# How the tile context orders the whole layer kernel: scheduling mode in the host wrapper

A Trainium2 kernel in Tile, reviewed for correctness before it was run.

## The reference

~~~python
import jax, jax.numpy as jnp
from jax import lax
import numpy as np
D_MODEL = 1024
BATCH = 1
SEQ = 512
DEPTH = 1
GRID_W = 64
CTX_LEN = 256
HEAD_DIM = 64
ATTN_Q_HEADS = 8
ATTN_KV_HEADS = 2
ATTN_GROUP = ATTN_Q_HEADS // ATTN_KV_HEADS
WINDOW = 128
ATTN_BLOCK = 128
ROPE_BASE = 10000.0
DN_HEADS = 8
DN_HEAD_DIM = 64
CONV_W = 3
CHUNK = 64
N_DIR = 2
D_FF = 4 * D_MODEL
EPS = 1e-6
NEG_INF = -1e30
ATTN_WIDTH = ATTN_Q_HEADS * HEAD_DIM
KV_WIDTH = ATTN_KV_HEADS * HEAD_DIM
DN_WIDTH = DN_HEADS * DN_HEAD_DIM
IN_SPLITS = (ATTN_WIDTH, KV_WIDTH, KV_WIDTH, DN_WIDTH, DN_WIDTH, DN_WIDTH, DN_WIDTH,
             N_DIR * DN_HEADS, N_DIR * DN_HEADS, D_MODEL, D_MODEL)
IN_WIDTH = 4 * DN_WIDTH + ATTN_WIDTH + 2 * KV_WIDTH + 2 * N_DIR * DN_HEADS + 2 * D_MODEL
kernel_name = "hybrid_swa_gdn_dit_layer"
def rms_norm(x, g):
    xf = x.astype(jnp.float32)
    return xf * lax.rsqrt(jnp.mean(xf * xf, axis=-1, keepdims=True) + EPS) * g.astype(jnp.float32)
def l2_normalize(x):
    return x * lax.rsqrt(jnp.sum(x * x, axis=-1, keepdims=True) + EPS)
def split_cols(p):
    offsets = [int(o) for o in np.cumsum(IN_SPLITS)[:-1]]
    return jnp.split(p, offsets, axis=-1)
def axial_rope(x, row, col):
    half = HEAD_DIM // 2
    n_freq = half // 2
    freqs = ROPE_BASE ** (-jnp.arange(n_freq, dtype=jnp.float32) / n_freq)
    def rot(xh, pos):
        ang = pos.astype(jnp.float32)[:, None] * freqs
        cos = jnp.cos(ang)[None, :, None, :]
        sin = jnp.sin(ang)[None, :, None, :]
        x1, x2 = xh[..., :n_freq], xh[..., n_freq:]
        return jnp.concatenate([x1 * cos - x2 * sin, x1 * sin + x2 * cos], axis=-1)
    return jnp.concatenate([rot(x[..., :half], row), rot(x[..., half:], col)], axis=-1)
def centred_short_conv(x, w):
    pad = CONV_W // 2
    T = x.shape[1]
    xp = jnp.pad(x, ((0, 0), (pad, CONV_W - 1 - pad), (0, 0)))
    y = sum(xp[:, tap:tap + T] * w[tap] for tap in range(CONV_W))
    return jax.nn.silu(y)
def gated_delta_chunked(q, k, v, g_log, beta, s0):
    B, T, H, dk = q.shape
    n = T // CHUNK
    def chunks(a):
        return jnp.moveaxis(a.reshape((B, n, CHUNK, H) + a.shape[3:]), 3, 1)
    qc, kc, vc = chunks(q), chunks(k), chunks(v)
    gc, bc = chunks(g_log), chunks(beta)
    G = jnp.cumsum(gc, axis=-1)
    idx = jnp.arange(CHUNK)
    strict = idx[:, None] > idx[None, :]
    incl = idx[:, None] >= idx[None, :]
    diff = G[..., :, None] - G[..., None, :]
    dec_strict = jnp.where(strict, jnp.exp(jnp.where(strict, diff, 0.0)), 0.0)
    dec_incl = jnp.where(incl, jnp.exp(jnp.where(incl, diff, 0.0)), 0.0)
    kk = jnp.einsum('bhnid,bhnjd->bhnij', kc, kc)
    t_mat = jnp.eye(CHUNK, dtype=jnp.float32) + bc[..., :, None] * dec_strict * kk
    eG = jnp.exp(G)
    w_mat = lax.linalg.triangular_solve(t_mat, (bc * eG)[..., None] * kc, left_side=True, lower=True,
                                        unit_diagonal=True)
    u_v = lax.linalg.triangular_solve(t_mat, bc[..., None] * vc, left_side=True, lower=True,
                                      unit_diagonal=True)
    intra = dec_incl * jnp.einsum('bhnid,bhnjd->bhnij', qc, kc)
    q_dec = eG[..., None] * qc
    g_last = G[..., -1]
    k_tail = jnp.exp(g_last[..., None] - G)[..., None] * kc
    def step(S, xs):
        w_c, uv_c, qd_c, intra_c, kt_c, gl_c = xs
        u = uv_c - jnp.einsum('bhck,bhkv->bhcv', w_c, S)
        o = jnp.einsum('bhck,bhkv->bhcv', qd_c, S) + jnp.einsum('bhij,bhjv->bhiv', intra_c, u)
        S = jnp.exp(gl_c)[..., None, None] * S + jnp.einsum('bhck,bhcv->bhkv', kt_c, u)
        return S, o
    xs = tuple(jnp.moveaxis(a, 2, 0) for a in (w_mat, u_v, q_dec, intra, k_tail, g_last))
    s_final, o = lax.scan(step, s0, xs)
    o = jnp.transpose(o, (1, 0, 3, 2, 4)).reshape(B, T, H, v.shape[-1])
    return o, s_final
def bidir_delta(q, k, v, g, beta, s0_f, s0_b):
    o_f, s_f = gated_delta_chunked(q, k, v, g[:, :, 0], beta[:, :, 0], s0_f)
    flip = lambda a: jnp.flip(a, axis=1)
    o_b, s_b = gated_delta_chunked(flip(q), flip(k), flip(v), flip(g[:, :, 1]), flip(beta[:, :, 1]), s0_b)
    return o_f + flip(o_b), s_f, s_b
def window_ctx_attention(q, k, v, k_ctx, v_ctx, sink):
    B, S = q.shape[:2]
    L = k_ctx.shape[1]
    nb = S // ATTN_BLOCK
    qb = q.reshape(B, nb, ATTN_BLOCK, ATTN_KV_HEADS, ATTN_GROUP, HEAD_DIM)
    def band(a):
        ap = jnp.pad(a, ((0, 0), (ATTN_BLOCK, ATTN_BLOCK), (0, 0), (0, 0)))
        ap = ap.reshape(B, nb + 2, ATTN_BLOCK, ATTN_KV_HEADS, HEAD_DIM)
        return jnp.concatenate([ap[:, :-2], ap[:, 1:-1], ap[:, 2:]], axis=2)
    kb, vb = band(k), band(v)
    blk = jnp.arange(nb)[:, None, None]
    qpos = blk * ATTN_BLOCK + jnp.arange(ATTN_BLOCK)[None, :, None]
    kpos = (blk - 1) * ATTN_BLOCK + jnp.arange(3 * ATTN_BLOCK)[None, None, :]
    valid = (jnp.abs(qpos - kpos) <= WINDOW) & (kpos >= 0) & (kpos < S)
    scale = HEAD_DIM ** -0.5
    s_loc = jnp.einsum('bnqgrd,bnkgd->bngrqk', qb, kb) * scale
    s_loc = jnp.where(valid[None, :, None, None], s_loc, NEG_INF)
    s_ctx = jnp.einsum('bnqgrd,bkgd->bngrqk', qb, k_ctx) * scale
    s_sink = jnp.broadcast_to(sink.reshape(ATTN_KV_HEADS, ATTN_GROUP)[None, None, :, :, None, None],
                              s_loc.shape[:-1] + (1,))
    p = jax.nn.softmax(jnp.concatenate([s_loc, s_ctx, s_sink], axis=-1).astype(jnp.float32), axis=-1)
    n_loc = 3 * ATTN_BLOCK
    o = (jnp.einsum('bngrqk,bnkgd->bnqgrd', p[..., :n_loc], vb)
         + jnp.einsum('bngrqk,bkgd->bnqgrd', p[..., n_loc:n_loc + L], v_ctx))
    return o.reshape(B, S, ATTN_WIDTH)
def ctx_self_attention(q, k, v, sink):
    B, L = q.shape[:2]
    qg = q.reshape(B, L, ATTN_KV_HEADS, ATTN_GROUP, HEAD_DIM)
    s = jnp.einsum('bqgrd,bkgd->bgrqk', qg, k) * HEAD_DIM ** -0.5
    s_sink = jnp.broadcast_to(sink.reshape(ATTN_KV_HEADS, ATTN_GROUP)[None, :, :, None, None], s.shape[:-1] + (1,))
    p = jax.nn.softmax(jnp.concatenate([s, s_sink], axis=-1).astype(jnp.float32), axis=-1)
    o = jnp.einsum('bgrqk,bkgd->bqgrd', p[..., :L], v)
    return o.reshape(B, L, ATTN_WIDTH)
def trunk_layer(x, ctx, c, c_ctx, w_ada, b_ada, g_norm1, w_in, q_norm_g, k_norm_g, attn_sink, conv_w,
                a_log, dt_bias, dn_norm_g, w_br_attn, w_br_dn, w_out, g_norm2, w_mlp1, w_mlp2, update_ctx):
    B, S = x.shape[:2]
    L = ctx.shape[1]
    rows = S // GRID_W
    row = jnp.broadcast_to(jnp.arange(rows)[:, None], (rows, GRID_W)).reshape(-1)
    col = jnp.broadcast_to(jnp.arange(GRID_W)[None, :], (rows, GRID_W)).reshape(-1)
    mod = jax.nn.silu(c.astype(jnp.float32)) @ w_ada + b_ada
    mod_c = jax.nn.silu(c_ctx.astype(jnp.float32)) @ w_ada + b_ada
    sh1, sc1, gt1, sh2, sc2, gt2 = [m[:, None] for m in jnp.split(mod, 6, axis=-1)]
    csh1, csc1, cgt1, csh2, csc2, cgt2 = jnp.split(mod_c, 6, axis=-1)
    h = rms_norm(x, g_norm1) * (1.0 + sc1) + sh1
    hc = rms_norm(ctx, g_norm1) * (1.0 + csc1) + csh1
    aq, ak, av, dq, dk, dv, dz, da, db, ga, gd = split_cols(h @ w_in)
    caq, cak, cav, cdq, cdk, cdv, cdz, cda, cdb, cga, cgd = split_cols(hc @ w_in)
    def heads(a, n_heads):
        return a.reshape(a.shape[0], a.shape[1], n_heads, HEAD_DIM)
    q_a = axial_rope(rms_norm(heads(aq, ATTN_Q_HEADS), q_norm_g), row, col)
    k_a = axial_rope(rms_norm(heads(ak, ATTN_KV_HEADS), k_norm_g), row, col)
    v_a = heads(av, ATTN_KV_HEADS)
    k_ac = rms_norm(heads(cak, ATTN_KV_HEADS), k_norm_g)
    v_ac = heads(cav, ATTN_KV_HEADS)
    y_attn = window_ctx_attention(q_a, k_a, v_a, k_ac, v_ac, attn_sink)
    def dn_inputs(pq, pk, pv, pa, pb):
        qkv = centred_short_conv(jnp.concatenate([pq, pk, pv], axis=-1), conv_w)
        q_d, k_d, v_d = jnp.split(qkv, 3, axis=-1)
        q_d = l2_normalize(heads(q_d, DN_HEADS)) * DN_HEAD_DIM ** -0.5
        k_d = l2_normalize(heads(k_d, DN_HEADS))
        v_d = heads(v_d, DN_HEADS)
        T = pq.shape[1]
        beta = jax.nn.sigmoid(pb.reshape(pb.shape[0], T, N_DIR, DN_HEADS))
        g = -jnp.exp(a_log) * jax.nn.softplus(pa.reshape(pa.shape[0], T, N_DIR, DN_HEADS) + dt_bias)
        return q_d, k_d, v_d, g, beta
    s_zero = jnp.zeros((B, DN_HEADS, DN_HEAD_DIM, DN_HEAD_DIM), jnp.float32)
    o_dc, s_cf, s_cb = bidir_delta(*dn_inputs(cdq, cdk, cdv, cda, cdb), s_zero, s_zero)
    o_dl, _, _ = bidir_delta(*dn_inputs(dq, dk, dv, da, db), s_cf, s_cb)
    def merge(y_a, o_d, z, gate_a, gate_d):
        y_d = (rms_norm(o_d, dn_norm_g) * jax.nn.silu(heads(z, DN_HEADS))).reshape(z.shape)
        y = jax.nn.sigmoid(gate_a) * (y_a @ w_br_attn) + jax.nn.sigmoid(gate_d) * (y_d @ w_br_dn)
        return y @ w_out
    def mlp(s, shift, scale_m):
        hm = rms_norm(s, g_norm2) * (1.0 + scale_m) + shift
        return jnp.square(jax.nn.relu(hm @ w_mlp1)) @ w_mlp2
    x_new = x.astype(jnp.float32) + gt1 * merge(y_attn, o_dl, dz, ga, gd)
    x_new = x_new + gt2 * mlp(x_new, sh2, sc2)
    if update_ctx:
        q_ac = rms_norm(heads(caq, ATTN_Q_HEADS), q_norm_g)
        y_attn_c = ctx_self_attention(q_ac, k_ac, v_ac, attn_sink)
        ctx = ctx.astype(jnp.float32) + cgt1 * merge(y_attn_c, o_dc, cdz, cga, cgd)
        ctx = ctx + cgt2 * mlp(ctx, csh2, csc2)
    return x_new, ctx
def setup_inputs(seed: int = 0) -> dict:
    key = jax.random.key(seed)
    ks = jax.random.split(key, 24)
    f32 = jnp.float32
    nrm = lambda k, shape, s: jax.random.normal(k, shape, f32) * s
    dt = jnp.exp(jax.random.uniform(ks[12], (DEPTH, N_DIR, DN_HEADS), f32, np.log(1e-3), np.log(1e-1)))
    return {
        "x": nrm(ks[0], (BATCH, SEQ, D_MODEL), 1.0),
        "c": nrm(ks[1], (BATCH, D_MODEL), 1.0),
        "ctx": nrm(ks[2], (BATCH, CTX_LEN, D_MODEL), 1.0),
        "c_ctx": nrm(ks[3], (D_MODEL,), 1.0),
        "w_ada": nrm(ks[4], (DEPTH, D_MODEL, 6 * D_MODEL), 0.5 * D_MODEL ** -0.5),
        "b_ada": nrm(ks[5], (DEPTH, 6 * D_MODEL), 0.02),
        "g_norm1": 1.0 + nrm(ks[6], (DEPTH, D_MODEL), 0.1),
        "w_in": nrm(ks[7], (DEPTH, D_MODEL, IN_WIDTH), D_MODEL ** -0.5),
        "q_norm_g": 1.0 + nrm(ks[8], (DEPTH, HEAD_DIM), 0.1),
        "k_norm_g": 1.0 + nrm(ks[9], (DEPTH, HEAD_DIM), 0.1),
        "attn_sink": nrm(ks[10], (DEPTH, ATTN_Q_HEADS), 0.5),
        "conv_w": nrm(ks[11], (DEPTH, CONV_W, 3 * DN_WIDTH), CONV_W ** -0.5),
        "a_log": jnp.log(jax.random.uniform(ks[13], (DEPTH, N_DIR, DN_HEADS), f32, 1.0, 16.0)),
        "dt_bias": dt + jnp.log(-jnp.expm1(-dt)),
        "dn_norm_g": 1.0 + nrm(ks[14], (DEPTH, DN_HEAD_DIM), 0.1),
        "w_br_attn": nrm(ks[15], (DEPTH, ATTN_WIDTH, D_MODEL), ATTN_WIDTH ** -0.5),
        "w_br_dn": nrm(ks[16], (DEPTH, DN_WIDTH, D_MODEL), DN_WIDTH ** -0.5),
        "w_out": nrm(ks[17], (DEPTH, D_MODEL, D_MODEL), D_MODEL ** -0.5),
        "g_norm2": 1.0 + nrm(ks[18], (DEPTH, D_MODEL), 0.1),
        "w_mlp1": nrm(ks[19], (DEPTH, D_MODEL, D_FF), D_MODEL ** -0.5),
        "w_mlp2": nrm(ks[20], (DEPTH, D_FF, D_MODEL), D_FF ** -0.5),
    }
def reference(x, c, ctx, c_ctx, w_ada, b_ada, g_norm1, w_in, q_norm_g, k_norm_g, attn_sink, conv_w,
              a_log, dt_bias, dn_norm_g, w_br_attn, w_br_dn, w_out, g_norm2, w_mlp1, w_mlp2):
    out_dtype = x.dtype
    for layer in range(DEPTH):
        x, ctx = trunk_layer(x, ctx, c, c_ctx, w_ada[layer], b_ada[layer], g_norm1[layer], w_in[layer],
                             q_norm_g[layer], k_norm_g[layer], attn_sink[layer], conv_w[layer],
                             a_log[layer], dt_bias[layer], dn_norm_g[layer], w_br_attn[layer],
                             w_br_dn[layer], w_out[layer], g_norm2[layer], w_mlp1[layer], w_mlp2[layer],
                             update_ctx=layer < DEPTH - 1)
    return x.astype(out_dtype)
_drawn_inputs = setup_inputs
def setup_inputs(seed=0):
    import zlib
    import numpy as np
    out = dict(_drawn_inputs(seed))
    spreads = {}
    factors = {'ctx': 3.959,
     'g_norm1': 2.722,
     'q_norm_g': 8.0,
     'k_norm_g': 8.0,
     'attn_sink': 8.0,
     'dn_norm_g': 5.387}
    for name, (base, spread) in spreads.items():
        noise = np.random.default_rng([zlib.crc32(name.encode()), seed]).standard_normal(out[name].shape)
        drawn = base * np.exp(spread * noise) if base else spread * noise
        out[name] = __import__('jax').numpy.asarray(drawn.astype(out[name].dtype))
    for name, factor in factors.items():
        out[name] = (out[name] * factor).astype(out[name].dtype)
    return out
~~~

## The kernel before

This version passed the check below.

Parts that the change does not touch are left out, as marked.

~~~python
import numpy as np
from contextlib import ExitStack
import concourse.bass as bass
import concourse.tile as tile
from concourse import mybir
from concourse._compat import with_exitstack
F32 = mybir.dt.float32
F32R = mybir.dt.float32r
BF16 = mybir.dt.bfloat16
AF = mybir.ActivationFunctionType
ALU = mybir.AluOpType
AX = mybir.AxisListType
PSUM = bass.MemoryType.PSUM
NU = 167
NWR, NWS = 4, 2
FILL = 144, 28, 36, (8, 7, 3)
INV = 2, 12, 18, 0
QTS = 7, 5, 4, 7, 3, 6, 10, 7
CO = 1
LEAD = 0
ATT = 32
NHALF = 3
NONES = 36
AHEAD = 2
LATE = 1
HPAUSE = 2
FPAUSE, CPAUSE = 12, 12
NPL = ()
WEARLY = 0
ND1 = 3
NGD = 5
P = 128
D = 1024
KT = D // P
SEQ = 512
CTX = 256
TOK = SEQ + CTX
HD = 64
NH = 8
CH = 64
HC = CH // 2
NCC = CTX // CH
NCL = SEQ // CH
NC_ = NCC + NCL
WINDOW = 128
EPS = 1e-6
NEG = -1e30
SET_L, SET_E, SET_S = "natural_log_exp_and_others", "exp_and_others", "silu_and_others"
TABLES = {AF.Ln: [SET_L], AF.Exp: [SET_L, SET_E], AF.Tanh: [SET_E, SET_S], AF.Silu: [SET_S]}
T_AK, T_AV, T_AQ, T_AB = 0, 1, 2, 6
T_DK, T_DV, T_DQ, T_DZ = 7, 11, 15, 19
T_GA, T_GD = 23, 31
N_IN = 39
# ... lines 54 to 78 left out
def tile_layer(ctx: ExitStack, tc: tile.TileContext, I: dict, out: bass.AP, dbg=None):
    nc = tc.nc
    V, A, G, PE = nc.vector, nc.scalar, nc.gpsimd, nc.tensor
    base = -(-nc._sbuf_addr_for_side("left") // 32) * 32
    nc.alloc_sbuf_tensor("arena", [P, NU * 256], F32, side="left")
    const = ctx.enter_context(tc.tile_pool(name="const", bufs=1))
    sb = ctx.enter_context(tc.tile_pool(name="sb", bufs=1))
    ps = ctx.enter_context(tc.tile_pool(name="ps", bufs=1, space=PSUM))
# ... lines 87 to 91 left out
    psum = ps.tile([P, 8 * 512], F32, name="banks")
    banks = Arena(lambda o, n: psum[:, o:o + n], 512, 8)
    def small(shape, name, dt=F32, bufs=4, tag=None):
        return sb.tile(shape, dt, tag=tag or name, bufs=bufs, name=nm(name))
    alloc, bank = mem.get, lambda n=1: banks.get(n * 512)
    def cload(key, shape, dt=F32):
        t = const.tile(list(shape), F32, name=f"c_{key}")
# ... lines 99 to 108 left out
    def act(out_, in_, func, **kw):
        sets = TABLES.get(func)
        if sets and actg["set"] not in sets:
            head = A.preload_act_table_set(sets[0])
            for o in actg["ops"]:
                tc.add_manual_dep(head.ins, o.name, nosync, reason="table sets")
            actg.update(set=sets[0], head=head.ins, ops=[head.ins])
        r = A.activation(out_, in_, func, **kw)
        if sets:
            tc.add_manual_dep(r.ins, actg["head"].name, nosync, reason="table sets")
# ... lines 119 to 122 left out
    ones = const.tile([P, P], F32, name="ones")
    V.memset(ones, 1.0)
    epsc = const.tile([P, 1], F32, name="epsc")
    V.memset(epsc, EPS)
    epsc4 = const.tile([P, 1], F32, name="epsc4")
    V.memset(epsc4, 4 * EPS)
    onec = const.tile([P, 1], F32, name="onec")
# ... lines 130 to 135 left out
    qgs = const.tile([P, 1], F32, name="qgs")
# ... lines 137 to 144 left out
    nsink = const.tile([P, 8], F32, name="nsink")
# ... lines 146 to 157 left out
    bada1 = const.tile([P, KT], F32, name="bada1")
# ... lines 159 to 172 left out
    modA = const.tile([P, KT, 2], F32, name="modA")
    modS = const.tile([P, KT, 2], F32, name="modS")
# ... lines 175 to 186 left out
    def wload(src, n=KT, bufs=None):
        raw = sb.tile([P, KT, P], F32, tag="wr", bufs=NWR, name=nm("wr"))[:, :n]
# ... lines 189 to 191 left out
        else:
            hi, lo = (sb.tile([P, KT, P], F32, tag=t, bufs=NWS, name=nm(t))[:, :n] for t in ("wh", "wl"))
# ... lines 194 to 269 left out
    identb = const.tile([P, P], BF16, name="identb")
    V.tensor_copy(identb, ident)
    maskb = const.tile([P, 2, P], BF16, name="maskb")
# ... lines 273 to 315 left out
    def in_tile(ti, with_ctx):
        g = in_tile_steps(ti, with_ctx)
        while True:
            try:
                next(g)
            except StopIteration as e:
                return e.value
    def qk_norm(acc, n, gain, turn=False):
# ... lines 324 to 342 left out
    Q = [b.ap.rearrange("p (b j t) -> p b j t", b=4, j=4) for b in Qb]
    KH, KLo = [alloc(768, True), alloc(768, True)], [alloc(768, True), alloc(768, True)]
    VS = alloc(1536, True)
# ... lines 346 to 507 left out
    nega = const.tile([16, 1], F32, name="nega")
# ... lines 509 to 540 left out
    NM = NC_ * 4
# ... lines 542 to 549 left out
    gtok = const.tile([P, 2, NM], F32, name="gtok")
    btok = const.tile([P, 2, NM], F32, name="btok")
# ... lines 552 to 554 left out
    gsp = const.tile([P, 2, 2, NM], F32, name="gsp")
    split(gtok, gsp[:, 0], gsp[:, 1])
    eg = const.tile([P, 6, NM], F32, name="eg")
    eG, tb, tbO = eg[:, 0:2], eg[:, 2:4], eg[:, 4]
    egl = eg[:, 5:6]
    egl = const.tile([P, 2, NM], F32, name="egl")
# ... lines 561 to 571 left out
    bO = const.tile([P, NM], F32, name="bO")
# ... lines 573 to 576 left out
    ED = [alloc(1024, True) for _ in range(2)]
    EO = alloc(1024, True)
    NTO = [alloc(512, True) for _ in range(3)]
# ... lines 580 to 664 left out
    def combine(nto, XTf, XRf, XTb, XRb, XAf, XAb, inplace, between=lambda: None):
# ... lines 666 to 676 left out
        XO = bank()
# ... lines 678 to 709 left out
    KTM, VTM = [None] * 3, [None] * 3
# ... lines 711 to 770 left out
    XA = [None, None]
# ... lines 772 to 849 left out
    modT = const.tile([P, 4, 8], F32, name="modT")
    const.tile([P, 8], F32, name="pad")
    def late_mod(grp):
        for j in range(8):
            wa = sb.tile([P, KT, P], F32, tag="wr", bufs=NWR, name=nm("wa")).rearrange("p k c -> p (k c)")
# ... lines 855 to 880 left out
    def chain_step(d, step):
# ... lines 882 to 889 left out
        if S is not None:
# ... lines 891 to 896 left out
            R = Rb.ap
            V.tensor_tensor(hv(R), hv(z[:, 0:256]), bc(eG[:, d, m4], HD), op=ALU.mult)
            V.scalar_tensor_tensor(R, vt, -0.5, R, op0=ALU.mult, op1=ALU.add)
        else:
            R = vt
# ... lines 902 to 1002 left out
    IA = [alloc(2048, True), alloc(2048, True)]
# ... lines 1004 to 1071 left out
    Y = [alloc(1024) for _ in range(8)]
# ... lines 1073 to 1091 left out
    halves = [slice(0, 256), slice(256, 512)]
    cut = lambda xs, cols: [(hi[:, cols], lo[:, cols]) for hi, lo in xs]
    def residual(ct, acc, cols):
        x = xn_[ct][:, cols]
        V.scalar_tensor_tensor(x, acc.ap[:, cols], gt1h[:, ct:ct + 1], x, op0=ALU.mult, op1=ALU.add)
        sq = ssq if ct == 0 else alloc(512)
        A.activation(sq[:, cols], x, AF.Square)
        if ct:
            V.tensor_tensor(ssq[:, cols], ssq[:, cols], sq[:, cols], op=ALU.add)
            sq.free()
    for ct in range(8 - NHALF):
        w = wnext()
        acc = bank()
        mm3(acc.ap, w, ys)
        run_late(2)
        residual(ct, acc, slice(0, 512))
        acc.free()
    run_late(24)
    rx = alloc(512)
    mA = small([P, 8], "mA2", bufs=1)
    V.scalar_tensor_tensor(mA, modT[:, 2], 1.0, g2, op0=ALU.add, op1=ALU.mult)
    HM = alloc(8 * 1024, True)
    ms = [(r32(HM[:, k * 1024:k * 1024 + 512]), r32(HM[:, k * 1024 + 512:k * 1024 + 1024])) for k in range(KT)]
    wlast = [wnext() for _ in range(NHALF)]
    accs = [bank() for _ in range(NHALF)]
    wfirst = []
    def norm(cols):
        ssx = bank()
        PE.matmul(ssx[:, cols], ones, ssq[:, cols], start=True, stop=True)
        act(rx[:, cols], ssx[:, cols], AF.Ln, bias=epsc, scale=1.0 / D)
        ssx.free()
        act(rx[:, cols], rx[:, cols], AF.Exp, scale=-0.5)
        for kt in range(KT):
            t = alloc(256)
            modulate(t.ap, xn_[kt][:, cols], rx[:, cols], mA[:, kt:kt + 1], modT[:, 1, kt:kt + 1],
                     f32_(ms[kt][0][:, cols]), f32_(ms[kt][1][:, cols]),
                     G if kt in NPL else V)
            t.free()
    first = []
    def load_first():
        for i in range(NHALF):
            bufs = [alloc(1024), alloc(1024)]
            first.append([bufs, wload(I["wm1"][i], bufs=bufs)])
    if WEARLY:
        load_first()
    for n, cols in enumerate(halves):
        for i in range(NHALF):
            if n and i == NHALF - 1:
                norm(halves[0])
            mm3(accs[i][:, cols], wlast[i], cut(ys, cols))
            residual(8 - NHALF + i, accs[i], cols)
    for b in accs:
        b.free()
    if not WEARLY:
        load_first()
    for f in first:
        f.append(bank())
    for n, cols in enumerate(halves):
        for i, (_, w, acc) in enumerate(first):
            mm3(acc[:, cols], w, cut(ms, cols))
            if n == i == 0:
                norm(halves[1])
    for b in [ssq, rx]:
        b.free()
    for b in Y:
        b.free()
    FT = 8
    for hf in range(4):
        act_ = []
        for f in range(FT):
            if first:
                bufs, _, acc = first.pop(0)
            else:
                bufs = [alloc(1024), alloc(1024)]
                w = wload(I["wm1"][hf * FT + f], bufs=bufs)
                acc = bank()
                mm3(acc.ap, w, ms)
            r, hl = alloc(1024), alloc(1024)
            A.activation(r[:, :512], acc.ap, AF.Relu)
            acc.free()
            V.tensor_tensor(r[:, 512:], r[:, :512], r[:, :512], op=ALU.mult)
            split(r[:, 512:], hl[:, :512], hl[:, 512:])
            for b in bufs + [r]:
                b.free()
            act_.append(hl)
            if hf == 0:
                next(late)
        if hf == 0:
            for _ in late:
                pass
            scr.free()
        xs = [(r32(b[:, :512]), r32(b[:, 512:])) for b in act_]
        for ct in range(8):
            acc = bank()
            bufs = [alloc(1024), alloc(1024)]
            w = wload(I["wm2"][ct * 4 + hf], bufs=bufs)
            mm3(acc.ap, w, xs)
            V.scalar_tensor_tensor(xn_[ct], acc.ap, modT[:, 3, ct:ct + 1], xn_[ct], op0=ALU.mult, op1=ALU.add)
            for b in bufs + [acc]:
                b.free()
            if hf == 3:
                nc.sync.dma_start(out=out[ct], in_=xn_[ct])
        for b in act_:
            b.free()
def _constants():
    c = {}
    i = np.arange(P)
    c["ident"] = np.eye(P, dtype=np.float32)
    c["bones"] = (i[:, None] // 64 == i[None] // 64).astype(np.float32)
    m = np.zeros((P, 2, P), np.float32)
    m[:, 0] = np.where(i[None] >= i[:, None], 0.0, NEG)
    m[:, 1] = np.where(i[None] <= i[:, None], 0.0, NEG)
    c["masks"] = m.reshape(P, 256)
    nf = HD // 4
    fr = (np.float32(10000.0) ** (-np.arange(nf, dtype=np.float32) / np.float32(nf))).astype(np.float32)
    t = np.arange(SEQ)
    pos = np.stack([t // 64, t % 64]).astype(np.float32)
    f = np.arange(HD)
    ang = pos[f // 32][:, :] * fr[f % 16][:, None]
    sgn = np.where(f % 32 < 16, -1.0, 1.0)[:, None]
    c["cost"] = np.tile(np.cos(ang).astype(np.float32), (2, 1))
    c["sint"] = np.tile((np.sin(ang) * sgn).astype(np.float32), (2, 1))
    l, j = i[:, None], i[None]
    blk, half = l // CH == j // CH, l // HC == j // HC
    first = lambda v: v % CH < HC
    tri = np.zeros((P, 10, P), np.float32)
    for n, cond in enumerate((half & (l > j), half & (l < j), blk & (l <= j), blk & (l >= j), blk & (l > j), blk & (l < j),
                              half & (l > j) & first(j), half & (l < j) & ~first(j),
                              blk & first(j) & ~first(l), blk & ~first(j) & first(l))):
        tri[:, n] = cond
    c["tri"] = tri.reshape(P, 1280)
    l, j = (i % HC)[:, None], np.arange(HC)[None]
    c["mi"] = np.stack([l <= j, l >= j], 1).astype(np.float32)
    c["nmask"] = -np.stack([j >= l, j <= l], 1).astype(np.float32)
    r = np.arange(HC)
    c["lowm"] = np.tile((r[:, None] > r[None]).astype(np.float32).reshape(1, -1), (P, 1))
    return c
def pack(i):
    def blk(w):
        k, n = w.shape
        return np.ascontiguousarray(w.reshape(k // P, P, n // P, P).transpose(2, 1, 0, 3))
    cols = lambda v: v.reshape(-1, P).T
    a = {}
    x, c_, cx, cn = i["x"][0], i["c"][0], i["ctx"][0], i["c_ctx"]
    a["xT"] = np.ascontiguousarray(x.T.reshape(4, 2, P, SEQ).transpose(0, 2, 1, 3).reshape(4, P, 1024))
    a["ctxT"] = np.ascontiguousarray(cx.T.reshape(2, 4, P, CTX).transpose(0, 2, 1, 3).reshape(2, P, 1024))
    a["cc"] = np.ascontiguousarray(np.stack([cols(c_), cols(cn)], -1))
    wa = i["w_ada"][0]
    ka = wa.reshape(KT, P, 6, KT, P)
    w1 = np.stack([ka[:, :, 1], ka[:, :, 0]], 0).transpose(3, 1, 2, 0, 4)
    a["wada1"] = np.ascontiguousarray(w1.reshape(KT, 2, 4, P, 256).transpose(0, 1, 3, 2, 4).reshape(KT, 2, P, 1024))
    a["wada2"] = np.ascontiguousarray(ka[:, :, 2:].transpose(2, 3, 4, 0, 1).reshape(4, 8, P, 1024))
    a["crow"] = np.ascontiguousarray(np.stack([np.broadcast_to(v, (P, D)) for v in (c_, cn)]))
    w = i["w_in"][0]
    o = np.cumsum([0, 512, 128, 128, 512, 512, 512, 512, 16, 16, 1024, 1024])
    aq, ak, av, dq, dk, dv, dz, da, db, ga, gd = (w[:, o[n]:o[n + 1]] for n in range(11))
    dz = dz.reshape(D, 2, 2, 2, HD).transpose(0, 1, 3, 2, 4).reshape(D, 512)
    wbd = i["w_br_dn"][0].reshape(2, 2, 2, HD, D).transpose(0, 2, 1, 3, 4).reshape(512, D)
    aqp = aq.reshape(D, 2, 4, HD).transpose(0, 2, 1, 3).reshape(D, 512)
    z16 = np.zeros((D, 16), np.float32)
    ab = np.concatenate([da, z16, db, z16, np.zeros((D, 64), np.float32)], 1)
    a["win"] = blk(np.concatenate([ak, av, aqp, ab, dk, dv, dq, dz, ga, gd], 1))
    wba = i["w_br_attn"][0].reshape(2, 4, HD, D).transpose(1, 0, 2, 3).reshape(512, D)
    a["wbr"] = np.stack([blk(wba), blk(wbd)])
    a["wout"] = blk(i["w_out"][0])
    a["wm1"] = blk(i["w_mlp1"][0])
    m2 = i["w_mlp2"][0].reshape(4, 8, P, 8, P)
    a["wm2"] = np.ascontiguousarray(m2.transpose(3, 0, 2, 1, 4).reshape(32, P, KT, P))
    prm = np.zeros((P, 188), np.float32)
    prm[:, 0:48] = cols(i["b_ada"][0])
    prm[:, 48:56] = cols(i["g_norm1"][0])
    prm[:, 56:64] = cols(i["g_norm2"][0])
    prm[:, 64] = np.tile(i["q_norm_g"][0], 2)
    prm[:, 65] = np.tile(i["k_norm_g"][0], 2)
    prm[:, 66] = np.tile(i["dn_norm_g"][0], 2)
    prm[:, 67:75] = i["attn_sink"][0][None]
    prm[:, 75:111] = i["conv_w"][0].reshape(3, 12, P).transpose(2, 1, 0).reshape(P, 36)
    prm[0:16, 111] = i["a_log"][0].reshape(-1)
    prm[0:16, 112] = i["dt_bias"][0].reshape(-1)
    sel = np.zeros((64, 2, 4, 2, 2), np.float32)
    for h in range(2):
        for q in range(4):
            for kind in range(2):
                for d in range(2):
                    sel[kind * 32 + d * 8 + 2 * q + h, h, q, kind, d] = 1.0
    prm[0:64, 113:145] = sel.reshape(64, 32)
    prm[:, 145] = -1.0 * (np.arange(P) % CH < HC)
    prm[:, 146] = -1.0 * (np.arange(P) % CH >= HC)
    prm[0::32, 184] = prm[1::32, 185] = 1.0
    a["prm"] = prm
    a.update(_constants())
    return a
def kernel(**inputs):
    import concourse.bacc as bacc
    from concourse.bass_utils import run_bass_kernel_spmd
    arrays = pack({k: np.asarray(v) for k, v in inputs.items()})
    nc = bacc.Bacc("TRN2", target_bir_lowering=False, num_devices=1)
    aps = {k: nc.dram_tensor(f"in_{k}", v.shape, mybir.dt.from_np(v.dtype), kind="ExternalInput").ap()
           for k, v in arrays.items()}
    out = nc.dram_tensor("out_0", (KT, P, SEQ), F32, kind="ExternalOutput").ap()
    with tile.TileContext(nc, schedule_with_timeline_sim=True) as tc:
        tile_layer(tc, aps, out)
    r = run_bass_kernel_spmd(nc, [{f"in_{k}": v for k, v in arrays.items()}], core_ids=[0])
    o = r.results[0]["out_0"]
    return np.ascontiguousarray(o.reshape(D, SEQ).T)[None]
~~~

## The change

The kernel's source already interleaves its phases by hand, with generators, pause counts and prefetch depths, so the order in which the code is written is meant to be a good issue order. The change asks the tile framework to keep that order by building the context with `linearize=True` instead of the timeline-simulated scheduler. Data flow, buffers, arithmetic and host packing stay as they were.

~~~diff
--- before.py
+++ after.py
@@ -1288,9 +1288,9 @@
     nc = bacc.Bacc("TRN2", target_bir_lowering=False, num_devices=1)
     aps = {k: nc.dram_tensor(f"in_{k}", v.shape, mybir.dt.from_np(v.dtype), kind="ExternalInput").ap()
            for k, v in arrays.items()}
     out = nc.dram_tensor("out_0", (KT, P, SEQ), F32, kind="ExternalOutput").ap()
-    with tile.TileContext(nc, schedule_with_timeline_sim=True) as tc:
+    with tile.TileContext(nc, linearize=True) as tc:
         tile_layer(tc, aps, out)
     r = run_bass_kernel_spmd(nc, [{f"in_{k}": v for k, v in arrays.items()}], core_ids=[0])
     o = r.results[0]["out_0"]
     return np.ascontiguousarray(o.reshape(D, SEQ).T)[None]
~~~

## The check

The check is the build for the chip, then a run in the instruction-level simulator with its race detector on. The run must end, and the outputs must be finite and agree with the reference within bounds. The ways it can end:

A. it passes
B. a data race: two accesses to the same memory (SBUF, PSUM or DRAM) that nothing orders, a PSUM bank conflict among them
C. a semaphore race: a wait that different increments can meet, or an increment or clear that is not ordered with a wait and can change what the wait sees
D. deadlock or hang: instructions wait on each other for ever, whether the build finds the cycle, the simulator stops, or the run times out
E. NaN or inf turns up in an output or on the way
F. wrong values: finite, but they differ from the reference by more than the check allows
G. a read of memory that was never written or still holds another tile's data, or an access out of bounds
H. the build refuses the kernel: no space, an operand or instruction that the hardware rules do not allow, or a check of the builder such as low-precision accumulation
I. the chip stops the program with an error

## The review, before the run

The edit touches no operand, shape or constant. It replaces `schedule_with_timeline_sim=True` by `linearize=True`, so instructions must come out in the order in which the code writes them. The question is whether the written order alone can be executed, or whether the old version relied on reordering.

**Data order (safe).** Tile still derives read-after-write and write-after-read dependencies, and a stricter order removes overlap rather than adding it. The PSUM banks come from one tile, `psum = ps.tile([P, 8 * 512], F32, name="banks")`. The visible `bank()` / `free()` pairs follow program order. No new race, semaphore race or bank conflict follows from the edit.

**Split banks (safe).** The half-column accumulations write `accs[i][:, cols]` for columns 0:256, then 256:512 of one bank. The Trainium skill's PSUM page says that a start clears the written-bits of the bank, not its data. The first half is complete before the second starts, so its values survive.

**Activation tables (safe).** `act` makes each new table head depend on operations written earlier, and each activation depend on its head. All these edges point backward in program order, so they agree with linear order and close no cycle by themselves.

**Numerics (safe).** The operations and the order of each visible accumulation are the same. No new NaN source or change of rounding is visible.

**Arena buffers (safe where visible).** `mem.get` and `.free()` are called as the code is traced. `load_first()` gives every early MLP weight its own `bufs = [alloc(1024), alloc(1024)]`. Its raw tile should be finished once it is split, so three loads fit `NWR = 4`.

**Rotating pool tiles (least trust).** A tile takes its slot at its first write, and a slot is released only after every access of the old tile. The scheduler may run a later reader early to free a slot. Linear order may not.

`wload` without `bufs` takes `hi, lo` from tags `wh` and `wl` with `bufs=NWS`, where `NWS = 2`. The output projection ends with `wlast = [wnext() for _ in range(NHALF)]` and `NHALF = 3`. No visible caller of `wnext` frees arena buffers for its weights, unlike the `wm1` and `wm2` loops. These weights therefore appear to live in the two-slot tags.

In written order:

1. Weight 0 is split into slot 0.
2. Weight 1 is split into slot 1.
3. Weight 2's first write needs slot 0. That needs every matmul on weight 0 done, including the pass `n = 1, i = 0`.
4. Those matmuls, `mm3(accs[i][:, cols], wlast[i], cut(ys, cols))`, are all written after the three `wnext()` calls.

The scheduler can escape. It runs `(n=0,i=0)`, `(0,1)` and `(1,0)` first, because none of them needs weight 2. Slot 0 is then released, weight 2 is split, and `(0,2)` follows. This is legal because the accumulators differ, the two halves of `ssq` are disjoint and `ys` is ready. With a linear order the split of weight 2 waits for matmuls that stand behind it, which is a cycle.

The same pattern probably appears earlier. The constant name `AHEAD` is the only ground for this: the printed lines do not show how many weights `wnext` loads ahead. If a third pair is split before the current matmul is written, the cycle closes at an earlier weight.

The body of `wnext` is not shown. It would be safe if it prefetched only raw tiles into the four `wr` slots and split later. Even so, three returned weights must be held together in `wlast`, and `mm3` takes them in already split form elsewhere. The remaining doubt is a hidden path giving those three separate storage, or a linear mode that still allows slot-driven reordering.

The slot cycle would be found while the kernel is built, before any simulated instruction.

Chances: A 24%, B 2%, C 2%, D 64%, E 1%, F 2%, G 2%, H 3%, I 0%.

Forecast: D.

## The result

The version deadlocked.

~~~text
DeadlockException: Deadlock detected!
Tile wh_611_6226 (needed by I-6228, InstActivation from kernel.py::194) is waiting for a slot of tag 'wh' of pool 'sb' (bufs=2); all of that tag's slots are held by wh_601_6182, wh_608_6220.
If the tiles on a line above must be live at the same time, raise bufs= for their tag or give some of them another tag.
  line 1292, in kernel: with tile.TileContext(nc, linearize=True) as tc:
~~~

## Why

The only changed line is `with tile.TileContext(nc, linearize=True) as tc:`. The slot counts, the weight loader and the matmuls are those of the version that passed. The slots therefore suffice for some order, but not for the order in which the code is written.

The short tag is `wh`. In `wload`, a call without `bufs` takes its hi and lo tiles from tags `wh` and `wl` with `bufs=NWS`, and `NWS` is 2. The message blames an activation from `kernel.py::194`, directly after that allocation. It reports both slots held and a third tile wanting one.

The visible place with three such weights alive is the end of the output projection: `wlast = [wnext() for _ in range(NHALF)]` with `NHALF = 3`. In code order:

1. All three `wnext()` calls are written first, so all three splits come before any matmul that uses these weights.
2. Then comes the loop over `halves`, with `mm3(accs[i][:, cols], wlast[i], cut(ys, cols))`. With `n` before `i`, the order is (0,0), (0,1), (0,2), (1,0), (1,1), (1,2).

Every weight is read in both passes. The earliest release of any slot is therefore after (1,0), the last read of the first weight. The waiter, the third weight's split, stands before (1,0) in the code. It waits for the first weight's slot. That slot waits for (1,0), and linear order keeps (1,0) behind the waiter. That is the cycle.

Keeping only the matmuls in code order would not help. (0,2) needs the third split and stands before (1,0).

The earlier scheduler could place (0,0), (0,1) and (1,0) before the third split. Nothing visible makes (1,0) depend on (0,2): the accumulators differ, and `residual` works on the other column half. That it chose exactly this order is not shown.

The tool's numbers fit this place, if both are running counters:

- `wh_608_6220` and `wh_611_6226` are three names and six ids apart. Three names is one `wload` (`wr`, `wh`, `wl`). Six ids would be three tiles plus a DMA and two split operations, which leaves no room for a matmul group between these two.
- `wh_601_6182` is 38 ids before `wh_608_6220`, so about 32 ids lie between, beyond one load. That leaves room for one full `mm3` and its residual. The names are seven apart, four more than one load takes, and the printed code does not settle whose those four are. This fits a weight fetched ahead during the last trip of `for ct in range(8 - NHALF)`.

The message does not name the call site, and the bodies of `wnext` and `mm3` are not printed. This identification is a reading of the code and the numbers.

No repair is shown. The smallest that a run supports is to put `schedule_with_timeline_sim=True` back, since that version passed. It cures this case, although the kernel then still depends on reordering.

To keep `linearize=True`, the code itself must change (not run). Either write (0,0), (0,1) and (1,0) before the third weight is split, or, if the arena has room there, give the third weight arena buffers as `load_first` does.

`NWS = 3` would also supply the slot, but space is doubtful. One more slot in two tags of 4 KiB tiles costs 8 KiB per partition. The arena takes 167 KiB, `wr` 16 KiB, and `wh` and `wl` would take 24 KiB. That is 207 KiB before any constant tile, and the Trainium skill's SBUF page gives about 208 KiB usable.

The build stops at the first deadlock, so whether other places also need reordering is not settled.

## On a chip

The build ends with the exception, so no program reaches the chip. If this order were forced onto it with the same waits, TensorE would stop at the third weight's first matmul and never reach the one that frees the slot. This rests on the code's order and on the Trainium skill's page on debugging hangs, which names unsatisfiable waits as a cause of hangs; it was not run.

## The review in hindsight

The review forecast D and named the tag, the slot count and the cycle. The deciding step was to ask whether the passing version had needed reordering, and then to count three weights in `wlast` against `NWS = 2`. It placed the last use of weight 0 in the pass `n = 1, i = 0`, behind all three `wnext()` calls. It also showed an order open to the old scheduler, which explains how the same slots could have passed.

One side remark is weaker: "The same pattern probably appears earlier." It rests on the constant name `AHEAD` alone. The message gives two loads back to back after a gap wide enough for a matmul group. That fits `wlast` and lends the remark no support, though it does not exclude a place in the lines left out.

## What to carry to other kernels

When a change fixes the issue order to code order, recheck every rotating tag as if the old scheduler had been part of the design. At each first write of a tile, count the earlier tiles of its tag whose last access stands later in the code; if that count has reached `bufs`, the new tile can get no slot in that order. Look first at lists that collect several tiles before a loop uses them, above all when the loop makes two passes over them. As to the slots, a pass under a reordering scheduler shows only that some order fits them.
